# A change to a kernel

A Trainium2 kernel in Tile for eight cores. Each change is traced through the code before it is run; then its result is given, and at the end why.

## The inputs

From the reference program:

~~~python
D_MODEL = 1024
BATCH = 1
SEQ = 512
DEPTH = 1
CHUNK = 64
MIX_WIDTH = D_MODEL
A_HEADS = 8
A_KV_HEADS = 2
A_HEAD_DIM = 64
A_WIDTH = A_HEADS * A_HEAD_DIM
WINDOW = 128
WINDOW_CHUNKS = max(1, round(WINDOW / CHUNK))
B_HEADS = 4
B_KEY_DIM = 128
B_VAL_DIM = 128
B_WIDTH = B_HEADS * B_VAL_DIM
ROPE_BASE = 10000.0
GN_EPS = 1e-5
REL_BUCKETS = 32
REL_MAX_DIST = 128
N_GROUPS = 4
EXPERTS_PER_GROUP = 4
N_EXPERTS = N_GROUPS * EXPERTS_PER_GROUP
TOP_K_IN_GROUP = 2
D_EXPERT = 512
RMS_EPS = 1e-6
IN_SPLITS = [A_WIDTH, A_KV_HEADS * A_HEAD_DIM, A_KV_HEADS * A_HEAD_DIM,
             B_HEADS * B_KEY_DIM, B_HEADS * B_KEY_DIM, B_WIDTH, B_WIDTH]
IN_COLS = sum(IN_SPLITS)
kernel_name = "hymba_swa_sink_retention_hier_moe"
_drawn_inputs = setup_float32
def setup_float32(seed: int = 0) -> dict:
    key = jax.random.key(0)
    ks = jax.random.split(key, 17)
    f = jnp.float32
    nrm = lambda k, shape, s: jax.random.normal(k, shape, f) * s
    return {
        "x": nrm(ks[0], (BATCH, SEQ, D_MODEL), 1.0),
        "norm1_g": 1.0 + nrm(ks[1], (DEPTH, D_MODEL), 0.01),
        "w_in": nrm(ks[2], (DEPTH, D_MODEL, IN_COLS), D_MODEL ** -0.5),
        "attn_sinks": nrm(ks[3], (DEPTH, A_HEADS), 0.5),
        "rel_bias": nrm(ks[4], (REL_BUCKETS, A_HEADS), 0.5),
        "ret_gn_g": 1.0 + nrm(ks[5], (DEPTH, B_WIDTH), 0.01),
        "w_out": nrm(ks[6], (DEPTH, MIX_WIDTH, D_MODEL), MIX_WIDTH ** -0.5),
        "norm2_g": 1.0 + nrm(ks[7], (DEPTH, D_MODEL), 0.01),
        "router_group_w": nrm(ks[8], (DEPTH, D_MODEL, N_GROUPS), D_MODEL ** -0.5),
        "router_group_b": nrm(ks[9], (DEPTH, N_GROUPS), 0.01),
        "router_expert_w": nrm(ks[10], (DEPTH, D_MODEL, N_EXPERTS), D_MODEL ** -0.5),
        "router_expert_b": nrm(ks[11], (DEPTH, N_EXPERTS), 0.01),
        "w_gate": nrm(ks[12], (DEPTH, N_EXPERTS, D_MODEL, D_EXPERT), D_MODEL ** -0.5),
        "w_up": nrm(ks[13], (DEPTH, N_EXPERTS, D_MODEL, D_EXPERT), D_MODEL ** -0.5),
        "w_down": nrm(ks[14], (DEPTH, N_EXPERTS, D_EXPERT, D_MODEL), D_EXPERT ** -0.5),
        "final_norm_g": 1.0 + nrm(ks[15], (D_MODEL,), 0.01),
    }
def setup_float32(seed=0):
    import zlib
    import numpy as np
    out = dict(_drawn_inputs(seed))
    spreads = {}
    factors = {'norm1_g': 3.044,
     'attn_sinks': 64.0,
     'ret_gn_g': 5.344,
     'norm2_g': 4.455,
     'router_group_b': 36.768,
     'router_expert_b': 16.765,
     'final_norm_g': 32.846}
    for name, (base, spread) in spreads.items():
        noise = np.random.default_rng([zlib.crc32(name.encode()), seed]).standard_normal(out[name].shape)
        drawn = base * np.exp(spread * noise) if base else spread * noise
        out[name] = __import__('jax').numpy.asarray(drawn.astype(out[name].dtype))
    for name, factor in factors.items():
        out[name] = (out[name] * factor).astype(out[name].dtype)
    return out
def setup_inputs():
    return {k: jnp.asarray(v).astype(jnp.bfloat16) for k, v in setup_float32(0).items()}
~~~

## The kernel

This version passes the check below. Parts that the changes do not touch are left out, as marked.

~~~python
import math
import numpy as np
from concourse import mybir
import concourse.bass as bass
F32 = mybir.dt.float32
BF = mybir.dt.bfloat16
I32 = mybir.dt.int32
ALU = mybir.AluOpType
ACT = mybir.ActivationFunctionType
AX = mybir.AxisListType
CORES = ("core_a", "core_b", "hbm")
CAP = 96
ROWS = 16
G8 = [list(range(8))]
def input_shard_spec():
    return {
        "w_gate": (None, CORES, None, None),
        "w_up": (None, CORES, None, None),
        "w_down": (None, CORES, None, None),
    }
def _bucket(rel):
    n = np.abs(rel)
    large = 8 + (
        np.log(np.maximum(n, 1).astype(np.float32) / np.float32(8))
        / np.float32(math.log(16))
        * np.float32(8)
    ).astype(np.int32)
    large = np.minimum(large, 15)
    return np.where(rel > 0, 16, 0) + np.where(n < 8, n, large)
def _tables():
    import ml_dtypes
    bf = ml_dtypes.bfloat16
    t = {}
    inv = (10000.0 ** (-np.arange(64, dtype=np.float32) / np.float32(64))).astype(np.float32)
    ang = (np.arange(512, dtype=np.float32)[:, None] * inv[None]).astype(np.float32)
    cos, sin = np.cos(ang.astype(np.float64)), np.sin(ang.astype(np.float64))
    half_tab = np.concatenate([cos, -sin, sin], axis=1).astype(np.float32)
    m = np.arange(128)[:, None]
    n = np.arange(128)[None, :]
    rot = np.stack([half_tab[256 * (c % 2) : 256 * (c % 2) + 256].reshape(2, 128, 192).transpose(1, 0, 2) for c in range(8)])
    dec = np.zeros((4, 128, 128), np.float32)
    col = np.zeros((8, 128, 7), np.float32)
    for c in range(8):
        h, half = c // 2, c % 2
# ... lines 45 to 48 left out
        col[c, :, 1] = g**-256.0
        col[c, :, 2] = 16 * (np.arange(128) // 16)
        for i in range(2):
            loc = 128 * i + np.arange(128.0)
            col[c, :, 3 + i] = g ** (255.0 - loc)
            col[c, :, 5 + i] = g ** (loc + 1.0) * 128.0**-0.5
    t["rot"] = rot
    t["dec"] = dec
    t["col"] = col
    rel = np.arange(-191, 128)
    t["onehot"] = (np.arange(32)[:, None] == _bucket(rel)[None, :]).astype(bf)
    q = 127 - np.arange(128)[:, None]
    cc = np.arange(192)[None, :]
    jw = cc - 64 * (q // 64)
    amask = np.zeros((2, 128, 2, 192), np.float32)
    amask[:] = np.where((jw >= 0) & (jw < 128), 0.0, -1e30)[None, :, None, :]
    amask[0, :, 0, 0:64] = -1e30
    t["amask"] = amask.astype(bf)
    p = np.arange(128)
    c32 = np.zeros((128, 256), np.float32)
    c32[:, 0:128] = np.eye(128)
    c32[:, 128:192] = p[:, None] % 64 == np.arange(64)[None, :]
    c32[:, 192:256] = 1.0
    t["c32"] = c32
    t["ij"] = np.concatenate([np.eye(128), np.eye(128)[::-1]], axis=1).astype(bf)
    cb = np.zeros((128, 960), np.float32)
    same = p[:, None] // 16 == p[None, :] // 16
    cb[:, 0:128] = same & (p[:, None] < p[None, :])
    cb[:, 768:896] = same
    q64 = np.arange(64)
    cb[0:64, 896:960] = (q64[:, None] // 32 == q64[None, :] // 32) & (q64[:, None] < q64[None, :])
    cb[:, 128:256] = p[:, None] < p[None, :]
    cb[:, 256:384] = 1.0
    cb[:, 384:512] = p[None, :]
    for a in range(4):
        for b in range(16):
            cb[np.arange(8) * 16 + b, 512 + a * 64 + a * 16 + b] = 1.0
    t["cb"] = cb.astype(bf)
    return t
def kernel(tc, ins, outs):
    nc = tc.nc
    pid = nc.partition_id()
    T = {k: nc.inline_tensor(v, name="tab_" + k) for k, v in _tables().items()}
    scr = nc.dram_tensor("bias_scratch", [8 * 319], BF, kind="Internal")
# ... lines 93 to 95 left out
    V, S, P, PE = nc.vector, nc.scalar, nc.gpsimd, nc.tensor
    from contextlib import ExitStack
    with ExitStack() as es:
        cp = es.enter_context(tc.sbuf_pool(name="cp", bufs=1))
        wp = es.enter_context(tc.sbuf_pool(name="wp", bufs=2))
        def T1(shape, dt, name, tag=None):
            return cp.tile(shape, dt, name=name, tag=tag or name)
        def after(inst, other, sync=False):
            kind = mybir.DependencyClass.Sync if sync else mybir.DependencyClass.NoSync
            name = other if isinstance(other, str) else other.ins.name
            tc.add_manual_dep(inst.ins, name, mybir.DependencyInfo(kind, mybir.DependencyReason.DATA), reason="order")
        half = pid % 2
        duo = pid // 2
        def pinned(eng):
            last = [None]
            class Pin:
                def __getattr__(self, op):
                    f = getattr(eng, op)
                    def call(*args, **kw):
                        inst = f(*args, **kw)
                        if last[0] is not None:
                            after(inst, last[0])
                        last[0] = inst
                        return inst
                    return call
            return Pin()
        PE, V, S, P = pinned(nc.tensor), pinned(nc.vector), pinned(nc.scalar), pinned(nc.gpsimd)
        ij = T1([128, 256], BF, "ij")
        xt = T1([128, 3, 1024], BF, "xt", "s0")
        g8 = [T1([8, 128], BF, f"g8{i}") for i in range(2)]
        oh = T1([32, 319], BF, "oh")
        rb = T1([32, 8], BF, "rb")
        nc.sync.dma_start(out=xt[:, 1, :], in_=x[bass.ds(256 * half, 128), :])
        nc.sync.dma_start(out=xt[0:64, 0, :], in_=x[bass.ds(192 * half, 64), :])
        nc.scalar.dma_start(out=ij[:], in_=T["ij"][:, :])
        for i, name in enumerate(("norm1_g", "norm2_g")):
            nc.scalar.dma_start(out=g8[i][:], in_=ins[name][0].rearrange("(k p) -> k p", p=128))
        nc.scalar.dma_start(out=oh[:], in_=T["onehot"][:, :])
        nc.scalar.dma_start(out=rb[:], in_=ins["rel_bias"][:, :])
        nc.sync.dma_start(out=xt[:, 2, :], in_=x[bass.ds(256 * half + 128, 128), :])
        win = T1([128, 8, 768], BF, "win", "s3")
        wv = w_in.rearrange("(k p) c -> p k c", p=128)
        def load_win(src, dst, n):
            return nc.sync.dma_start(out=win[:, :, dst : dst + n], in_=wv[:, :, bass.ds(src, n)])
        rot = T1([128, 2, 192], F32, "rot")
        load_win(1280 + 128 * duo, 0, 128)
        load_win(1792 + 128 * duo, 128, 128)
        nc.sync.dma_start(out=rot[:], in_=T["rot"][bass.ds(pid, 1)].rearrange("o p t c -> (o p) t c"))
        c32 = T1([128, 256], F32, "c32")
        nc.sync.dma_start(out=c32[:], in_=T["c32"][:, :])
        load_win(768 + 128 * duo, 256, 128)
        load_win(2304 + 128 * duo, 640, 128)
        load_win(512 + 64 * (pid // 4), 512, 64)
        load_win(640 + 64 * (pid // 4), 576, 64)
        load_qa = load_win(128 * duo, 384, 128)
        ident = c32[:, 0:128]
        col = T1([128, 7], F32, "col")
        nc.gpsimd.dma_start(out=col[:], in_=T["col"][bass.ds(pid, 1)].rearrange("o p c -> (o p) c"))
        sinkb = T1([128, 2], BF, "sinkb")
        nc.gpsimd.dma_start(out=sinkb[:], in_=ins["attn_sinks"][0:1, bass.ds(2 * duo, 2)].partition_broadcast(128))
        dec = T1([128, 128], F32, "dec")
        nc.gpsimd.dma_start(out=dec[:], in_=T["dec"][bass.ds(duo, 1)].rearrange("o m n -> (o m) n"))
        gnb = T1([128, 128], BF, "gnb")
        nc.gpsimd.dma_start(out=gnb[:], in_=ins["ret_gn_g"][0:1, bass.ds(128 * duo, 128)].partition_broadcast(128))
        amask = T1([128, 2, 192], BF, "amask")
        nc.gpsimd.dma_start(out=amask[:], in_=T["amask"][bass.ds(half, 1)].rearrange("o p t c -> (o p) t c"))
        identb = ij[:, 0:128]
        mhalf = T1([128, 4], F32, "mhalf")
        V.memset(mhalf[:], -0.5)
        def rsqrt(o, i, eps):
            V.tensor_scalar(o, i, eps, None, ALU.add)
            return P.tensor_tensor(o, o, mhalf[0 : o.shape[0], 0 : o.shape[1]], ALU.pow)
        def prsqrt(o, i, eps):
            P.tensor_scalar(o, i, eps, None, ALU.add)
            return P.tensor_tensor(o, o, mhalf[0 : o.shape[0], 0 : o.shape[1]], ALU.pow)
        fp_ctx = tc.psum_pool(name="fp", bufs=4)
        fp = fp_ctx.__enter__()
        pj_ctx = tc.psum_pool(name="pjp", bufs=4)
        pjp = pj_ctx.__enter__()
        def PS(shape, name, dt=F32):
            return fp.tile(shape, dt, name=name, tag="a")
        def PJ(name):
            return pjp.tile([128, 512], F32, name=name, tag="pj")
# ... lines 179 to 184 left out
        def idle(n):
            for _ in range(n):
                PE.matmul(wps[:], lhsT=zt[:, 0:128], rhs=zt[:], start=True, stop=True)
        idle(4)
        g12 = T1([128, 16], F32, "g12")
# ... lines 190 to 196 left out
        fps = PS([2, 319], "fps")
        PE.matmul(fps[:], lhsT=rbd[:], rhs=oh[:], start=True, stop=True)
        fsb = T1([2, 319], BF, "fsb")
        S.activation(fsb[:], fps[:], ACT.Copy, scale=8.0)
        hk = T1([128, 2, 192], BF, "hk")
        for h in range(2):
# ... lines 203 to 207 left out
        junk = wp.tile([128, 1024], BF, name="junk")
        V.scalar_tensor_tensor(junk[:], xt[:, 1, :], 1.0, xt[:, 1, :], ALU.mult, ALU.mult, accum_out=ssq[:, 1:2])
        junk = wp.tile([128, 1024], BF, name="junk")
        V.scalar_tensor_tensor(junk[:], xt[:, 2, :], 1.0, xt[:, 2, :], ALU.mult, ALU.mult, accum_out=ssq[:, 2:3])
        xh = T1([128, 8, 320], BF, "xh", "s1")
        xl = T1([128, 8, 320], BF, "xl", "s2")
        toks = (slice(0, 64), slice(64, 192), slice(192, 320))
        pk = [PJ("pk0"), PJ("pk1")]
        def part(out, t, k, c0, c1):
            for n, src in enumerate((xh, xl)):
                PE.matmul(out, lhsT=src[:, k, toks[t]], rhs=win[:, k, c0:c1], start=k == 0 and n == 0, stop=k == 7 and n == 1)
        def proj(out, t, c0, c1):
            for k in range(8):
                part(out, t, k, c0, c1)
        def turned(k):
            tp = PS([128, 320], "tp")
            ks_ = slice(128 * k, 128 * k + 128)
            PE.matmul(tp[:, 64:192], lhsT=xt[:, 1, ks_], rhs=identb, start=True, stop=True)
            PE.matmul(tp[:, 0:64], lhsT=xt[:, 0, ks_], rhs=identb[:, 0:64], start=True, stop=True)
            PE.matmul(tp[:, 192:320], lhsT=xt[:, 2, ks_], rhs=identb, start=True, stop=True)
            S.activation(xh[:, k, :], tp[:], ACT.Copy, scale=g1[:, k : k + 1])
            V.scalar_tensor_tensor(xl[:, k, :], tp[:], g1[:, k : k + 1], xh[:, k, :], ALU.mult, ALU.subtract)
        for k in range(3):
# ... lines 231 to 241 left out
        junk = wp.tile([128, 1024], BF, name="junk")
        S.activation(junk[0:64], xt[0:64, 0, :], ACT.Square, accum_out=ssq[0:64, 0:1])
        dg = T1([128, 320], F32, "dg")
        for t in range(2):
# ... lines 246 to 256 left out
        def rotate(dst, src, r, tab):
            ta = wp.tile([128, 128], F32, name="ta")
            tb = wp.tile([128, 128], F32, name="tb")
            V.scalar_tensor_tensor(
                ta[:].rearrange("p (u c) -> p u c", u=2), src.rearrange("p (u c) -> p u c", u=2), r,
                tab[:, 0:64].unsqueeze(1).to_broadcast([128, 2, 64]), ALU.mult, ALU.mult,
            )
            V.scalar_tensor_tensor(tb[:, 0:64], src[:, 64:128], r, tab[:, 64:128], ALU.mult, ALU.mult)
            V.scalar_tensor_tensor(tb[:, 64:128], src[:, 0:64], r, tab[:, 128:192], ALU.mult, ALU.mult)
            V.tensor_tensor(dst, ta[:], tb[:], ALU.add)
        for t in range(2):
            r = rs1[:, t + 1 : t + 2]
            rotate(rk[:, t, :], pk[t][:, 0:128], rkq[:, t : t + 1], rot[:, t, :])
            pv = PJ("pv")
            proj(pv[:, 0:128], t + 1, 128, 256)
            S.activation(vt[:, t, :], pv[:, 0:128], ACT.Copy, scale=r)
        prsqrt(rs1[0:64, 0:1], ssq[0:64, 0:1], 1024e-6)
        P.tensor_scalar(dg[0:64, toks[0]], identb[0:64, 0:64], rs1[0:64, 0:1], None, ALU.mult)
# ... lines 275 to 279 left out
        lst0 = PS([128, 128], "lst0")
        PE.matmul(lst0[:], lhsT=rk[:, 0, :], rhs=vt[:, 0, :], start=True, stop=True)
        l0g = T1([128, 128], F32, "l0g")
        S.activation(l0g[:], lst0[:], ACT.Copy, scale=col[:, 1:2])
        rall = T1([128, 8, 128], F32, "rall", "s4")
        ag = tc.collective(replica_groups=G8, shared_outs=[rall[:]], sems=1)
        cc = ag.__enter__()
        inc = cc.remote_dma_broadcast_einops(rall[:], lsum[:], remote_sem=cc.sems[0], repeat="R p f -> S p R f")
        trig_state = cc.last_trigger.ins.name
        cc.wait_inc(cc.sems[0], inc, acquire=[rall[:]])
        ag.__exit__(None, None, None)
        SP = pinned(nc.sync)
        after(load_qa, trig_state, True)
        late = []
        def later(out, in_):
            i = SP.dma_start(out=out, in_=in_)
            after(i, load_qa)
            late.append(i)
# ... lines 298 to 300 left out
        rbb = T1([64, 20], BF, "rbb")
        cb = T1([128, 960], BF, "cb")
        gfb = T1([64, 512], BF, "gfb")
        gfv = ins["final_norm_g"].rearrange("(h d) -> h d", h=2)
# ... lines 305 to 309 left out
        def load_wo(k):
            later(wo[:, k : k + 2], wov[:, k : k + 2])
        load_wo(4)
        load_wo(6)
        for t in range(2):
            for hf in range(2):
                p0 = 32 * t + 16 * hf
                later(xo[p0 : p0 + 16, :], x[bass.ds(256 * hf + 128 * t + 16 * pid, 16), :])
        load_wo(0)
        later(rwb[:, :, 0:4], ins["router_group_w"][0].rearrange("(k p) e -> p k e", p=128))
        later(rwb[:, :, 4:20], ins["router_expert_w"][0].rearrange("(k p) e -> p k e", p=128))
        later(cb[:], T["cb"][:, :])
        load_wo(2)
        later(rbb[:, 0:4], ins["router_group_b"][0:1, :].partition_broadcast(64))
# ... lines 324 to 327 left out
        def load_moe(e, w, src, n):
            v = ins[src][0, e].rearrange("(k p) f -> p k f", p=128)
            for q in range(2):
                later(w[:, e, n * q : n * q + n], v[:, n * q : n * q + n])
# ... lines 332 to 336 left out
        def ret_query(t):
            pq = PJ("pq")
            proj(pq[:, 0:128], t + 1, 256, 384)
            rotate(rq[:, t, :], pq[:, 0:128], rkq[:, 2 + t : 3 + t], rot[:, t, :])
# ... lines 341 to 345 left out
        for t in range(2):
            P.tensor_tensor(hm[:, t], hk[:], amask[:, t, :].unsqueeze(1).to_broadcast([128, 2, 192]), ALU.add)
        nsink = T1([128, 2], F32, "nsink")
        P.tensor_scalar(nsink[:], sinkb[:], -1.0, None, ALU.mult)
        ptl = [T1([128, 2, 256], F32, f"pt{t}") for t in range(2)]
        rr = T1([128, 2, 128], F32, "rr")
        P.tensor_scalar(rr[:, 0, :], rall[:, bass.ds(2 * duo, 1), :].rearrange("p o f -> p (o f)"), col[:, 0:1], None, ALU.mult)
        P.tensor_tensor(rr[:, 1, :], l0g[:], rr[:, 0, :], ALU.add)
        P.memset(ptl[1][:, :, 0:64], 0.0)
        def to_T(dst, src):
            tt = PS([128, 128], "tt")
            PE.transpose(tt[:], src, ident)
            S.copy(dst, tt[:])
        sds, zbs, sms, pts, vgs = [], [], [], [], []
        def att_scores(t):
            c = slice(128 * t, 128 * t + 128)
            sa = [PS([128, 192], f"sa{h}") for h in range(2)]
            for h in range(2):
                PE.matmul(sa[h][:], lhsT=ij[:, 128:256], rhs=hm[:, t, h], start=True, stop=False)
            for h in range(2):
                hp_ = slice(64 * h, 64 * h + 64)
                PE.matmul(sa[h][:], lhsT=aqT[hp_, c], rhs=(ak2 if h else kv)[hp_, 128 * t : 128 * t + 192], start=False, stop=True)
            return sa
        def ret_scores(t):
            sp_ = PJ("sps")[:, 0:128]
            PE.matmul(sp_, lhsT=kT[:, t, :], rhs=qT[:, t, :], start=True, stop=True)
            sd = T1([128, 128], F32, f"sd{t}")
            V.tensor_tensor(sd[:], sp_, dec[:], ALU.mult)
            sds.append(sd)
        def softmax(t, sa):
            sm = T1([128, 16], F32, f"sm{t}")
            for h in range(2):
                V.tensor_reduce(sm[:, h : h + 1], sa[h][:], AX.X, ALU.max)
            V.scalar_tensor_tensor(sm[:, 2:4], sm[:, 0:2], -0.125, nsink[:], ALU.mult, ALU.min)
            for h in range(2):
                S.activation(ptl[t][:, h, 64:256], sa[h][:], ACT.Exp, bias=sm[:, 2 + h : 3 + h], scale=0.125, accum_out=sm[:, 4 + h : 5 + h])
            V.tensor_tensor(sm[:, 6:8], sm[:, 2:4], nsink[:], ALU.subtract)
            S.activation(sm[:, 8:10], sm[:, 6:8], ACT.Exp)
            sms.append(sm)
        def prob_turn(t):
            k0 = 64 if t == 0 else 0
            pT = [PS([128, 2, 128], f"pT{i}") for i in range(2)]
            for h in range(2):
                PE.transpose(pT[0][0 : 128 - k0, h, :], ptl[t][:, h, k0:128], ident)
            for h in range(2):
                PE.transpose(pT[1][:, h, :], ptl[t][:, h, 128:256], ident)
            return pT
        def prob_copy(t, pT):
            kk = 64 if t == 0 else 128
            sm = sms[t]
            pTs = T1([128, 2, 2, 128], F32, f"pTs{t}")
            S.copy(pTs[0:kk, 0], pT[0][0:kk])
            V.tensor_copy(pTs[:, 1], pT[1][:])
            V.tensor_tensor(sm[:, 10:12], sm[:, 4:6], sm[:, 8:10], ALU.add)
            V.reciprocal(sm[:, 12:14], sm[:, 10:12])
            pts.append(pTs)
        def gate(t):
            vg = PJ("vg")
            proj(vg[:, 0:128], t + 1, 640, 768)
            vgs.append(vg)
        ops = []
        def ret_out_mm(t):
            o_ps = PJ("ops")[:, 0:128]
            PE.matmul(o_ps, lhsT=sds[t][:], rhs=vt[:, t, :], start=True, stop=False)
            PE.matmul(o_ps, lhsT=qT[:, t, :], rhs=rr[:, t, :], start=False, stop=True)
            ops.append(o_ps)
# ... lines 412 to 414 left out
        def ret_stat():
            for t in range(2):
                V.bn_stats(st[:, t], ops[t])
                V.bn_aggr(mv[:, t], st[:, t])
            prsqrt(rv[:], mv[:, :, 1], 1e-5)
        def ret_gate(t):
            th = T1([128, 128], F32, f"th{t}")
            S.activation(th[:], vgs[t][:, 0:128], ACT.Tanh, scale=rh[:, t : t + 1])
            gt = T1([128, 128], F32, f"gt{t}")
            V.scalar_tensor_tensor(gt[:], vgs[t][:, 0:128], rs1[:, t + 1 : t + 2], gn[:], ALU.mult, ALU.mult)
            V.scalar_tensor_tensor(th[:], th[:], 1.0, gt[:], ALU.add, ALU.mult)
            return th, gt
        def ret_mul(t, th, gt):
            V.scalar_tensor_tensor(gt[:], ops[t], mv[:, t, 0:1], th[:], ALU.subtract, ALU.mult)
        def ret_snd(t, gt):
            S.activation(snd[:, 1, t, :], gt[:], ACT.Copy, scale=rv[:, t : t + 1])
        def att_out(t):
            ya = PS([128, 2, 64], "ya")
            kk = 128 if t else 64
            for h in range(2):
                PE.matmul(ya[:, h, :], lhsT=pts[t][0:kk, 0, h, :], rhs=va[0:kk, t, :], start=True, stop=False)
                PE.matmul(ya[:, h, :], lhsT=pts[t][:, 1, h, :], rhs=va[:, t + 1, :], start=False, stop=True)
            for h in range(2):
                S.activation(snd[:, 0, t, 64 * h : 64 * h + 64], ya[:, h, :], ACT.Copy, scale=sms[t][:, 12 + h : 13 + h])
        aqk = [None, None]
        def queries(t):
            aqk[t] = PJ("aqk")
            feature_major(aqk[t][:, 0:128], 384, 64 + 128 * t, 192 + 128 * t)
            V.tensor_tensor(aqT[:, 128 * t : 128 * t + 128], aqk[t][:, 0:128], rbc[:, 64 + 128 * t : 192 + 128 * t], ALU.mult)
        def feature_major(out, w0, c0, c1):
            for k in range(8):
                for n, src in enumerate((xh, xl)):
                    PE.matmul(out, lhsT=win[:, k, w0 : w0 + 128], rhs=src[:, k, c0:c1], start=k == 0 and n == 0, stop=k == 7 and n == 1)
        def keys_values(t):
            c0, c1 = (0, 192) if t == 0 else (192, 320)
            p = aqk[t][:, 128 : 128 + c1 - c0]
            feature_major(p, 512, c0, c1)
            V.tensor_tensor(kv[:, c0:c1], p, rbc[:, c0:c1], ALU.mult)
            P.tensor_copy(ak2[64:128, c0:c1], kv[0:64, c0:c1])
        def deliver(sem, b, t):
            inc = cc.remote_dma_broadcast_einops(
                rcv[:, b, t], snd[:, b, t], remote_sem=cc.sems[sem], rearrange="R (S b) f -> S (R b) f", sizes={"b": 16}
            )
            cc.wait_inc(cc.sems[sem], inc, acquire=[rcv[:, b, t]])
            return cc.last_trigger.ins.name
        va_pss = []
        def values():
            va_ps = PJ("vaps")[:, 0:192].rearrange("p (t c) -> p t c", t=3)
            for t in range(3):
                PE.transpose(va_ps[0 : 64 if t == 0 else 128, t, :], kv[64:128, toks[t]], c32[64:128, 128:192])
            va_pss.append(va_ps)
        def copy_values():
            va_ps = va_pss[0]
            S.copy(va[0:64, 0, :], va_ps[0:64, 0, :])
            S.copy(va[:, 1:3, :], va_ps[:, 1:3, :])
# ... lines 470 to 503 left out
        ag = tc.collective(replica_groups=G8, shared_outs=[rcv[:]], sems=4)
        cc = ag.__enter__()
        x1p = []
        def opened(g):
            x1p.append(PJ("x1p"))
            p = x1p[g][:, 0:128].rearrange("p (d c) -> p d c", d=2)
            PE.matmul(x1p[g][:], lhsT=zt[:, 0:128], rhs=zt[:], start=True, stop=False)
            for dd in range(2):
                PE.matmul(p[:, dd], lhsT=xo[:, col_of(g, dd)], rhs=identb[:, 0:64], start=False, stop=False)
        def col_of(g, dd):
            return slice(128 * (2 * g + dd), 128 * (2 * g + dd) + 128)
        mm = T1([128, 8, 2, 64], BF, "mm")
        mT = [None, None]
        def turn_mixed(b):
            mT[b] = PS([128, 2, 128], "mT")
            for t in range(2):
                PE.transpose(mT[b][:, t, :], rcv[:, b, t, :], ident)
        def split_mixed(b):
            src = mT[b][:].rearrange("p t (j c) -> p t j c", c=32)
            hi = mm[:, 4 * b : 4 * b + 4, 0].rearrange("p k (t c) -> p t k c", t=2)
            lo = mm[:, 4 * b : 4 * b + 4, 1].rearrange("p k (t c) -> p t k c", t=2)
            S.copy(hi, src)
            V.tensor_tensor(lo, src, hi, ALU.subtract)
# ... lines 527 to 530 left out
        def mixed_by(g, b):
            p = x1p[g][:, 0:128].rearrange("p (d c) -> p d c", d=2)
            for dd in range(2):
                for kk in range(4 * b, 4 * b + 4):
                    for n in range(2):
                        PE.matmul(
                            p[:, dd], lhsT=wo[:, kk, col_of(g, dd)], rhs=mm[:, kk, n], start=False,
                            stop=b == 0 and dd == 1 and kk == 3 and n == 1,
                        )
# ... lines 540 to 565 left out
        def take(g):
            V.tensor_copy(x1T[:, 2 * g : 2 * g + 2], x1ps[g])
            return S.activation(sq[:, 2 * g : 2 * g + 2], x1T[:, 2 * g : 2 * g + 2], ACT.Square)
        def weigh(g):
            ds_ = slice(2 * g, 2 * g + 2)
            V.tensor_tensor(x1g[:, ds_], x1T[:, ds_], g2[:, ds_].unsqueeze(2).to_broadcast([128, 2, 64]), ALU.mult)
        def turn_back(g):
            for d in range(2 * g, 2 * g + 2):
                c = 128 * (d % 4)
                PE.transpose(ptps[g // 2][:, c : c + 128], x1g[:, d, :], identb)
        def logits(g):
            for d in range(2 * g, 2 * g + 2):
                PE.matmul(ss_ps, lhsT=sq[:, d, :], rhs=cb[:, 256:257], start=d == 0, stop=d == 7)
            for d in range(2 * g, 2 * g + 2):
                i = PE.matmul(lg_ps, lhsT=x1T[:, d, :], rhs=rw[:, d, :], start=d == 0, stop=d == 7)
            return i
        for g in range(3):
            mixed_by(g, 0)
# ... lines 584 to 595 left out
        turn_back(3)
        last_lg = PE.matmul(x1p[0][0:1, 0:1], lhsT=zt[:, 0:1], rhs=zt[:, 0:1], start=True, stop=True)
        rt = T1([64, 16], F32, "rt")
        V.tensor_scalar(rt[:, 1:2], ss_ps, 1024e-6, None, ALU.add)
        S.copy(pay[:, 512:1024], ptps[1][:])
        pj_ctx.__exit__(None, None, None)
        fp_ctx.__exit__(None, None, None)
        ps = es.enter_context(tc.psum_pool(name="ps", bufs=4, reuse_waits="tile"))
        pb = es.enter_context(tc.psum_pool(name="pb", bufs=2, reuse_waits="tile"))
        PE, V, S, P = nc.tensor, nc.vector, nc.scalar, nc.gpsimd
        def warm(n, behind, lhsT=None):
            w = ps.tile([128, 512], F32, name="warm", tag="a")
            lhsT = identb if lhsT is None else lhsT
            for _ in range(n):
                i = PE.matmul(w[0 : lhsT.shape[1], :], lhsT=lhsT, rhs=cb[0 : lhsT.shape[0], 0:512], start=True, stop=True)
                if behind is not None:
                    after(i, behind)
        P.tensor_tensor(rt[:, 1:2], rt[:, 1:2], mhalf[0:64, 0:1], ALU.pow)
        al = T1([128, 2, 4, 512], BF, "al", "s2")
        al2 = T1([128, 4, 20], F32, "al2")
        pay2 = T1([64, 20], F32, "pay2")
        P.memset(pay2[:], 0.0)
        ag = tc.collective(replica_groups=G8, shared_outs=[al[:], al2[:]], sems=3)
        cc = ag.__enter__()
        for hf in range(2):
            inc0 = cc.remote_dma_broadcast_einops(
                al[:, hf], pay[:, 512 * hf : 512 * hf + 512], remote_sem=cc.sems[hf], repeat="R (a b) c -> S (R b) a c", sizes={"b": 16}
            )
        trig_x1 = cc.last_trigger.ins.name
        lg = T1([64, 20], F32, "lg")
        RV = pinned(nc.vector)
        RV.scalar_tensor_tensor(lg[:], lg_ps, rt[:, 1:2], rbias[:], ALU.mult, ALU.add)
        rtb = T1([64, 1], BF, "rtb")
        P.tensor_copy(rtb[:], rt[:, 1:2])
# ... lines 630 to 635 left out
        RV.tensor_tensor(
            em[:].rearrange("p (g e) -> p g e", g=4), lg[:, 4:20].rearrange("p (g e) -> p g e", g=4),
            pen[:].unsqueeze(2).to_broadcast([64, 4, 4]), ALU.add,
        )
        eg = T1([64, 4], F32, "eg")
        i_eg = S.activation(eg[:], lg[:, 0:4], ACT.Exp, bias=rt[:, 3:4], accum_out=rt[:, 4:5])
        after(i_eg, last_sq)
        v8 = T1([64, 8], F32, "v8")
# ... lines 644 to 651 left out
        exm = T1([64, 16], F32, "exm")
        RV.scalar_tensor_tensor(exm[:], em[:], v8[:, 1:2], ex[:], ALU.is_ge, ALU.mult, accum_out=rt[:, 6:7])
        RV.reciprocal(rt[:, 7:8], rt[:, 6:7])
        RV.tensor_scalar(pay2[:, 0:16], exm[:], rt[:, 7:8], rt[:, 8:9], ALU.mult, ALU.mult)
        inc1 = cc.remote_dma_broadcast_einops(
            al2[:], pay2[:], remote_sem=cc.sems[2], repeat="R (a b) c -> S (R b) a c", sizes={"b": 16}
        )
        trig_r = cc.last_trigger.ins.name
        for hf in range(2):
            cc.wait_inc(cc.sems[hf], inc0, acquire=[al[:, hf]])
        cc.wait_inc(cc.sems[2], inc1, acquire=[al2[:]])
        ag.__exit__(None, None, None)
        for i, d in enumerate(late):
            if i >= 2:
                after(d, trig_mix if i < 5 else trig_r, True)
        S.activation(rt[:, 9:10], ex[:, 0:1], ACT.Silu)
        x1t = pb.tile([64, 1024], F32, name="x1t", tag="pj")
# ... lines 669 to 673 left out
        after(i_x1b, last_ex)
        gf = T1([64, 512], F32, "gf", "rot")
        after(S.activation(gf[:], gfb[:], ACT.Copy, scale=32.0), i_x1b)
        warm(10, i)
        mk = T1([128, 4, 2], BF, "mk")
        V.tensor_scalar(mk[:], al2[:, :, bass.ds(2 * pid, 2)], 0.0, None, ALU.is_gt)
        cwb = T1([128, 4, 2], BF, "cwb")
        P.tensor_copy(cwb[:], al2[:, :, bass.ds(2 * pid, 2)])
        pos_ps = ps.tile([128, 4, 2], F32, name="posps", tag="a")
        PE.matmul(pos_ps[:], lhsT=cb[:, 128:256], rhs=mk[:], start=True, stop=False)
        for s in range(3):
            n = 3 - s
            PE.matmul(
                pos_ps[:, s + 1 : 4, :], lhsT=cb[:, 256:384], rhs=mk[:, s : s + 1, :].to_broadcast([128, n, 2]), start=False, stop=s == 2
            )
        pm = T1([128, 4, 2], F32, "pm")
        V.tensor_scalar(pm[:], mk[:], -4096.0, 4096.0, ALU.mult, ALU.add)
        V.tensor_tensor(pm[:], pm[:], pos_ps[:], ALU.add)
        mp = es.enter_context(tc.sbuf_pool(name="mp", bufs=1))
        PE, V, S, P = pinned(nc.tensor), pinned(nc.vector), pinned(nc.scalar), pinned(nc.gpsimd)
        def select(base, C, pool):
            sel = pool.tile([128, 4, 2, C], BF, name="sel")
            pmb = pm
            if base:
                pmb = pool.tile([128, 4, 2], F32, name="pmb")
                V.tensor_scalar(pmb[:], pm[:], float(-base), None, ALU.add)
            for e in range(2):
                for a in range(4):
                    V.tensor_scalar(sel[:, a, e, :], cb[:, 384 : 384 + C], pmb[:, a, e : e + 1], al2[:, a, 16:17], ALU.is_equal, ALU.mult)
            return sel, pmb
        def gather(sel, C, pool):
            hg = pool.tile([128, 2, 8, C], BF, name="hg")
            for e in range(2):
                for q in range(2):
                    hp = ps.tile([128, 4, C], F32, name="hp", tag="a")
# ... lines 709 to 713 left out
                    if q:
                        V.tensor_copy(hg[:, e, 4:8, :], hp[:])
                    else:
                        S.copy(hg[:, e, 0:4, :], hp[:])
            return hg
        def hidden(e, hg, C, pool):
            gu = pb.tile([128, 2, 4, 128], F32, name="gu", tag="pj")
            for i, w in enumerate((wg, wu)):
                for f in range(4):
                    for k in range(8):
                        PE.matmul(
                            gu[:, i, f, 0:C], lhsT=w[:, e, k, 128 * f : 128 * f + 128], rhs=hg[:, e, k, :], start=k == 0, stop=k == 7
                        )
            sg = pool.tile([128, 4, C], BF, name=f"sg{e}")
            S.activation(sg[:], gu[:, 0, :, 0:C], ACT.Silu)
            ac = pool.tile([128, 4, C], BF, name=f"ac{e}")
            V.tensor_tensor(ac[:], gu[:, 1, :, 0:C], sg[:], ALU.mult)
            return ac
        def down(e, h, yp, ac):
            for f in range(4):
                PE.matmul(yp[:], lhsT=ac[:, f, :], rhs=wd[:, e, f, 512 * h : 512 * h + 512], start=f == 0, stop=f == 3)
# ... lines 735 to 738 left out
        mkp = mk16[:].rearrange("p a (r e) -> p a r e", e=2)
        P.tensor_tensor(mu16[:], mkp[:, :, :, 0], mkp[:, :, :, 1], ALU.add)
        P.tensor_scalar(mu16[:], mu16[:], 1.0, None, ALU.min)
        mu = T1([128, 4], BF, "mu")
        P.tensor_tensor(mu[:], mk[:, :, 0], mk[:, :, 1], ALU.add)
        P.tensor_scalar(mu[:], mu[:], 1.0, None, ALU.min)
        rid = T1([128, 4], F32, "rid")
        P.tensor_scalar(rid[:], mu[:], -4096.0, 4096.0, ALU.mult, ALU.add)
        own = T1([64, 8], F32, "own")
        ownb = T1([64, 8], BF, "ownb")
        pv = pay2[:, 0:16].rearrange("p (r e) -> p r e", e=2)
        P.tensor_tensor(own[:], pv[:, :, 0], pv[:, :, 1], ALU.add)
        P.tensor_scalar(ownb[:], own[:], 0.0, None, ALU.is_gt)
        P.tensor_scalar(own[:], ownb[:], -4096.0, 4096.0, ALU.mult, ALU.add)
        w = ps.tile([128, 512], F32, name="warm", tag="a")
        for _ in range(3):
            PE.matmul(w[:], lhsT=identb, rhs=cb[:, 0:512], start=True, stop=True)
        hg = gather(sel, CAP, mp)
        rk_ps = ps.tile([128, 48], F32, name="rkps", tag="a")
        ru, rn, ro = rk_ps[:, 0:4], rk_ps[:, 16:32], rk_ps[0:64, 32:40]
        PE.matmul(ru, lhsT=cb[:, 0:128], rhs=mu[:], start=True, stop=False)
        for t in range(2):
            PE.matmul(ru[:, 2 * t + 1 : 2 * t + 2], lhsT=cb[:, 768:896], rhs=mu[:, 2 * t : 2 * t + 1], start=False, stop=t == 1)
        for t in range(2):
            for a in range(2):
                PE.matmul(rn[:, 8 * t : 8 * t + 8], lhsT=cb[:, 768:896], rhs=mu16[:, 2 * t + a, :], start=a == 0, stop=a == 1)
        PE.matmul(ro, lhsT=cb[0:64, 896:960], rhs=ownb[:], start=True, stop=True)
        V.scalar_tensor_tensor(rid[:], ru, col[:, 2:3], rid[:], ALU.add, ALU.add)
        V.tensor_tensor(own[:], own[:], ro, ALU.add)
        over = T1([128, 16], BF, "over")
        V.tensor_scalar(over[:], rn, float(ROWS), 1024.0, ALU.is_gt, ALU.mult)
        D = T1([128, 4, 128], BF, "D")
        for a in range(4):
            P.tensor_scalar(D[:, a, :], cb[:, 384:512], rid[:, a : a + 1], None, ALU.is_equal)
        cm = T1([64, 8, 16], BF, "cm")
        V.tensor_tensor(
            cm[:], own[:].unsqueeze(2).to_broadcast([64, 8, 16]), cb[0:64, 384:400].unsqueeze(1).to_broadcast([64, 8, 16]), ALU.is_equal
        )
        acs = [hidden(0, hg, CAP, mp)]
        cnt_ps = ps.tile([128, 32], F32, name="cntps", tag="a")
        for a in range(4):
            PE.matmul(cnt_ps[:, 0:16], lhsT=cb[:, 256:384], rhs=mk16[:, a, :], start=a == 0, stop=a == 3)
        PE.matmul(cnt_ps[:, 16:32], lhsT=cb[:, 256:384], rhs=over[:], start=True, stop=True)
        cnt = T1([128, 1], I32, "cnt")
        V.tensor_reduce(cnt[:], cnt_ps[:], AX.X, ALU.max)
        ws_ps = ps.tile([CAP, 2], F32, name="wsps", tag="a")
        for e in range(2):
            for a in range(4):
                PE.matmul(ws_ps[:, e : e + 1], lhsT=sel[:, a, e, :], rhs=cwb[:, a, e : e + 1], start=a == 0, stop=a == 3)
        wsl = T1([CAP, 2], F32, "wsl")
        V.tensor_copy(wsl[:], ws_ps[:])
        sc_ps = ps.tile([CAP, 2, 2, 128], F32, name="scps", tag="a")
        for e in range(2):
            for t in range(2):
                for a in range(2):
                    PE.matmul(sc_ps[:, e, t, :], lhsT=sel[:, 2 * t + a, e, :], rhs=D[:, 2 * t + a, :], start=a == 0, stop=a == 1)
        sc = mp.tile([CAP, 2, 2, 128], BF, name="sc")
        V.tensor_copy(sc[:], sc_ps[:])
        ct_ps = ps.tile([128, 64], BF, name="ctps", tag="a")
        PE.transpose(ct_ps[:], cm[:].rearrange("p r b -> p (r b)"), identb[0:64, 0:64])
        ct = T1([128, 64], BF, "ct")
        V.tensor_copy(ct[:], ct_ps[:])
        acs.append(hidden(1, hg, CAP, mp))
        ys = mp.tile([CAP, 2, 2, 512], BF, name="ys")
        for e in range(2):
            for h in range(2):
                yp = ps.tile([CAP, 512], F32, name="yp", tag="a")
                down(e, h, yp, acs[e])
                if h:
                    V.tensor_scalar(ys[:, e, 1], yp[:], wsl[:, e : e + 1], None, ALU.mult)
                else:
                    S.activation(ys[:, e, 0], yp[:], ACT.Copy, scale=wsl[:, e : e + 1])
        Y = T1([128, 2, 1024], BF, "Y", "s4")
        for t in range(2):
            for h in range(2):
                yo = ps.tile([128, 512], F32, name="yo", tag="a")
                for e in range(2):
                    PE.matmul(yo[:], lhsT=sc[:, e, t, :], rhs=ys[:, e, h], start=e == 0, stop=e == 1)
                if h:
                    V.tensor_copy(Y[:, t, 512:1024], yo[:])
                else:
                    S.copy(Y[:, t, 0:512], yo[:])
        ov = out.rearrange("(u t p) d -> p t u d", p=128, u=2)
        def finish(t, cc, sems, terms, oa, rf, of, ob, fr):
            zp = ps.tile([64, 512], F32, name="zp", tag="a")
            for h in range(2):
                z = zp[32 * h : 32 * h + 32, :]
                PE.matmul(z, lhsT=identb[0:64, 32 * t : 32 * t + 32], rhs=x1b[:, 512 * h : 512 * h + 512], start=True, stop=False)
                for i, (w, y) in enumerate(terms(h)):
                    PE.matmul(z, lhsT=w, rhs=y, start=False, stop=i == len(terms(h)) - 1)
            junk = wp.tile([128, 1024], BF, name="junk")
            S.activation(junk[0:64, 0:512], zp[:], ACT.Square, accum_out=fr[:, t, 0:1])
            V.tensor_tensor(ob[:, t], zp[:], gf[:], ALU.mult)
            sizes = {"h": 2, "b": 16}
            inc_r = cc.remote_dma_broadcast_einops(
                rf[:, t, 0:4], fr[:, t, 0:1], remote_sem=sems[0], repeat="R (h a b) c -> S (R b) (h a c)", sizes=sizes
            )
            inc_o = cc.remote_dma_broadcast_einops(oa[:, t], ob[:, t], remote_sem=sems[1], repeat="R (h a b) c -> S (R b) (h a) c", sizes=sizes)
            cc.wait_inc(sems[0], inc_r, acquire=[rf[:, t, 0:4]])
            cc.wait_inc(sems[1], inc_o, acquire=[oa[:, t]])
        def store(t, oa, rf, of):
            r2 = T1([128, 2], F32, f"r2{t}")
            P.tensor_scalar(r2[:], rf[:, t, 0:2], 1024e-6, None, ALU.add)
            P.tensor_tensor(r2[:], r2[:], rf[:, t, 2:4], ALU.add)
            P.tensor_tensor(r2[:], r2[:], mhalf[:, 0:2], ALU.pow)
            for a in range(2):
                for h in range(2):
                    if a and h:
                        S.activation(of[:, t, a, h], oa[:, t, 2 * h + a], ACT.Copy, scale=r2[:, a : a + 1])
                    else:
                        V.tensor_scalar(of[:, t, a, h], oa[:, t, 2 * h + a], r2[:, a : a + 1], None, ALU.mult)
                nc.sync.dma_start(out=ov[:, t, a, :], in_=of[:, t, a].rearrange("p h c -> p (h c)"))
        def last_tiles(n):
            oa = T1([128, 2, 4, 512], BF, f"oa{n}", "s3")
            rf = T1([128, 2, 16], F32, f"rf{n}", "rf")
            of = T1([128, 2, 2, 2, 512], BF, f"of{n}", "s0")
            ob = T1([64, 2, 512], BF, f"ob{n}", "pt1")
            fr = T1([64, 2, 16], F32, f"fr{n}", "fr")
            return oa, rf, of, ob, fr
        yr = T1([128, 2, 1024], BF, "yr", "s1")
        tiles = last_tiles(0)
        ag = tc.collective(replica_groups=G8, shared_outs=[yr[:], tiles[0][:], tiles[1][:]], sems=6)
        cc = ag.__enter__()
        for t in range(2):
            inc = cc.remote_dma_broadcast_einops(yr[:, t], Y[:, t], remote_sem=cc.sems[t], rearrange="R (S b) c -> S (R b) c", sizes={"b": 16})
        for t in range(2):
            cc.wait_inc(cc.sems[t], inc, acquire=[yr[:, t]])
        for t in range(2):
            finish(t, cc, cc.sems[2 + 2 * t : 4 + 2 * t], lambda h: [(ct[:, 32 * t : 32 * t + 32], yr[:, t, 512 * h : 512 * h + 512])], *tiles)
        ag.__exit__(None, None, None)
        for t in range(2):
            store(t, *tiles[:3])
        PE, V, S, P = nc.tensor, nc.vector, nc.scalar, nc.gpsimd
        nmax = nc.values_load(cnt[0:1, 0:1], min_val=0, max_val=1 << 20)
        with tc.If(nmax > CAP):
            Yov = T1([128, 2, 4, 512], BF, "Yov", "wo")
            cw = T1([128, 4, 2], F32, "cw")
            with tc.sbuf_pool(name="mo", bufs=1) as mo:
                P.tensor_copy(cw[:], al2[:, :, bass.ds(2 * pid, 2)])
                for _ in range(2):
                    P.tensor_tensor(cw[:], cw[:], al2[:, :, 16:17].to_broadcast([128, 4, 2]), ALU.mult)
                def block(b):
                    C = 128
                    sel, pmb = select(b, C, mo)
                    selw = mo.tile([128, 4, 2, C], BF, name="selw")
                    for e in range(2):
                        for a in range(4):
                            P.tensor_scalar(selw[:, a, e, :], cb[:, 384 : 384 + C], pmb[:, a, e : e + 1], cw[:, a, e : e + 1], ALU.is_equal, ALU.mult)
                    hg = gather(sel, C, mo)
                    acs = [hidden(e, hg, C, mo) for e in range(2)]
                    scp = ps.tile([C, 2, 4, 128], BF, name="scp", tag="a")
# ... lines 890 to 892 left out
                    scd = mo.tile([C, 2, 4, 128], BF, name="scd")
                    V.tensor_copy(scd[:], scp[:])
                    yd = mo.tile([C, 2, 2, 512], BF, name="yd")
                    for e in range(2):
                        for h in range(2):
                            yp = ps.tile([C, 512], F32, name="yp", tag="a")
                            down(e, h, yp, acs[e])
                            V.tensor_copy(yd[:, e, h], yp[:])
                    for h in range(2):
                        for a in range(4):
                            yo = ps.tile([128, 512], F32, name="yo", tag="a")
                            for e in range(2):
                                PE.matmul(yo[:], lhsT=scd[:, e, a, :], rhs=yd[:, e, h], start=e == 0, stop=e == 1)
                            if b:
                                V.tensor_tensor(Yov[:, h, a], yo[:], Yov[:, h, a], ALU.add)
                            else:
                                V.tensor_copy(Yov[:, h, a], yo[:])
                    if b + C < 512:
                        with tc.If(nmax > b + C):
                            block(b + C)
                block(0)
            yr2 = T1([128, 2, 4, 512], BF, "yr2", "s1")
            with tc.collective(replica_groups=G8, shared_outs=[yr2[:]], sems=2) as cc:
                for h in range(2):
                    inc = cc.remote_dma_broadcast_einops(
                        yr2[:, h], Yov[:, h], remote_sem=cc.sems[h], rearrange="R (S b) a c -> S (R b) a c", sizes={"b": 16}
                    )
                for h in range(2):
                    cc.wait_inc(cc.sems[h], inc, acquire=[yr2[:, h]])
            tiles = last_tiles(1)
            ag = tc.collective(replica_groups=G8, shared_outs=[tiles[0][:], tiles[1][:]], sems=4)
            cc = ag.__enter__()
            for t in range(2):
                finish(
                    t, cc, cc.sems[2 * t : 2 * t + 2],
                    lambda h: [(cb[:, 512 + 64 * a + 32 * t : 544 + 64 * a + 32 * t], yr2[:, h, a, :]) for a in (2 * t, 2 * t + 1)], *tiles,
                )
            ag.__exit__(None, None, None)
            for t in range(2):
                store(t, *tiles[:3])
~~~

## The check

Each version is built for the chip and then run in the instruction-level simulator with its race detector on. The run must end, and the outputs must be finite and agree with the reference within bounds. A version can fail by a data race, a semaphore race, a deadlock, NaN or inf, wrong values, a read of memory that it has not written, or a refusal by the build. The simulator fills memory that was never written with NaN and refuses most reads of bytes that still belong to an earlier tile. Tile gives a tile its slot at its first write; tiles of one tag take their slots in the order in which the code first writes them, while other ready work may be reordered; a deadlock over slots is found when the kernel is built.

## Change 1, to the kernel above

~~~diff
--- before.py
+++ after.py
@@ -2,6 +2,7 @@
 import numpy as np
 from concourse import mybir
 import concourse.bass as bass
+from concourse.replica_groups import get_cc_xor_peer_info
 F32 = mybir.dt.float32
 BF = mybir.dt.bfloat16
 I32 = mybir.dt.int32
@@ -65,10 +66,12 @@
     amask[0, :, 0, 0:64] = -1e30
     t["amask"] = amask.astype(bf)
     p = np.arange(128)
-    c32 = np.zeros((128, 256), np.float32)
+    c32 = np.zeros((128, 384), np.float32)
     c32[:, 0:128] = np.eye(128)
     c32[:, 128:192] = p[:, None] % 64 == np.arange(64)[None, :]
     c32[:, 192:256] = 1.0
+    c32[:, 256:320] = p[:, None] % 32 == np.arange(64)[None, :] % 32
+    c32[:, 320] = 1024e-6 / 64
     t["c32"] = c32
     t["ij"] = np.concatenate([np.eye(128), np.eye(128)[::-1]], axis=1).astype(bf)
     cb = np.zeros((128, 960), np.float32)
@@ -141,7 +144,7 @@
         load_win(1280 + 128 * duo, 0, 128)
         load_win(1792 + 128 * duo, 128, 128)
         nc.sync.dma_start(out=rot[:], in_=T["rot"][bass.ds(pid, 1)].rearrange("o p t c -> (o p) t c"))
-        c32 = T1([128, 256], F32, "c32")
+        c32 = T1([128, 384], F32, "c32")
         nc.sync.dma_start(out=c32[:], in_=T["c32"][:, :])
         load_win(768 + 128 * duo, 256, 128)
         load_win(2304 + 128 * duo, 640, 128)
@@ -818,56 +821,56 @@
                     V.tensor_copy(Y[:, t, 512:1024], yo[:])
                 else:
                     S.copy(Y[:, t, 0:512], yo[:])
-        ov = out.rearrange("(u t p) d -> p t u d", p=128, u=2)
-        def finish(t, cc, sems, terms, oa, rf, of, ob, fr):
+        ov = out.rearrange("(a t r b) (h c) -> t h a b r c", a=2, t=2, r=8, h=2)
+        def finish(t, terms, ob):
             zp = ps.tile([64, 512], F32, name="zp", tag="a")
+            nf = ps.tile([64, 1], F32, name="nf", tag="a")
+            PE.matmul(nf[:], lhsT=c32[0:64, 192:256], rhs=c32[0:64, 320:321], start=True, stop=False)
             for h in range(2):
                 z = zp[32 * h : 32 * h + 32, :]
                 PE.matmul(z, lhsT=identb[0:64, 32 * t : 32 * t + 32], rhs=x1b[:, 512 * h : 512 * h + 512], start=True, stop=False)
                 for i, (w, y) in enumerate(terms(h)):
                     PE.matmul(z, lhsT=w, rhs=y, start=False, stop=i == len(terms(h)) - 1)
             junk = wp.tile([128, 1024], BF, name="junk")
-            S.activation(junk[0:64, 0:512], zp[:], ACT.Square, accum_out=fr[:, t, 0:1])
-            V.tensor_tensor(ob[:, t], zp[:], gf[:], ALU.mult)
-            sizes = {"h": 2, "b": 16}
-            inc_r = cc.remote_dma_broadcast_einops(
-                rf[:, t, 0:4], fr[:, t, 0:1], remote_sem=sems[0], repeat="R (h a b) c -> S (R b) (h a c)", sizes=sizes
-            )
-            inc_o = cc.remote_dma_broadcast_einops(oa[:, t], ob[:, t], remote_sem=sems[1], repeat="R (h a b) c -> S (R b) (h a) c", sizes=sizes)
-            cc.wait_inc(sems[0], inc_r, acquire=[rf[:, t, 0:4]])
-            cc.wait_inc(sems[1], inc_o, acquire=[oa[:, t]])
-        def store(t, oa, rf, of):
-            r2 = T1([128, 2], F32, f"r2{t}")
-            P.tensor_scalar(r2[:], rf[:, t, 0:2], 1024e-6, None, ALU.add)
-            P.tensor_tensor(r2[:], r2[:], rf[:, t, 2:4], ALU.add)
-            P.tensor_tensor(r2[:], r2[:], mhalf[:, 0:2], ALU.pow)
-            for a in range(2):
-                for h in range(2):
-                    if a and h:
-                        S.activation(of[:, t, a, h], oa[:, t, 2 * h + a], ACT.Copy, scale=r2[:, a : a + 1])
-                    else:
-                        V.tensor_scalar(of[:, t, a, h], oa[:, t, 2 * h + a], r2[:, a : a + 1], None, ALU.mult)
-                nc.sync.dma_start(out=ov[:, t, a, :], in_=of[:, t, a].rearrange("p h c -> p (h c)"))
-        def last_tiles(n):
-            oa = T1([128, 2, 4, 512], BF, f"oa{n}", "s3")
-            rf = T1([128, 2, 16], F32, f"rf{n}", "rf")
-            of = T1([128, 2, 2, 2, 512], BF, f"of{n}", "s0")
-            ob = T1([64, 2, 512], BF, f"ob{n}", "pt1")
-            fr = T1([64, 2, 16], F32, f"fr{n}", "fr")
-            return oa, rf, of, ob, fr
+            fr = T1([64, 16], F32, f"fr{t}")
+            S.activation(junk[0:64, 0:512], zp[:], ACT.Square, accum_out=fr[:, 0:1])
+            PE.matmul(nf[:], lhsT=c32[0:64, 256:320], rhs=fr[:, 0:1], start=False, stop=True)
+            P.tensor_tensor(fr[:, 8:9], nf[:], mhalf[0:64, 0:1], ALU.pow)
+            V.scalar_tensor_tensor(ob[:, t], zp[:], fr[:, 8:9], gf[:], ALU.mult, ALU.mult)
+        def store(t, oa):
+            for h in range(2):
+                for a in range(2):
+                    p0 = 32 * h + 16 * a
+                    (nc.scalar if h else nc.sync).dma_start(out=ov[t, h, a], in_=oa[p0 : p0 + 16, t])
+        def last_tiles():
+            return T1([64, 2, 8, 512], BF, "oa", "s3"), T1([64, 2, 512], BF, "ob", "pt1")
         yr = T1([128, 2, 1024], BF, "yr", "s1")
-        tiles = last_tiles(0)
-        ag = tc.collective(replica_groups=G8, shared_outs=[yr[:], tiles[0][:], tiles[1][:]], sems=6)
+        oa, ob = last_tiles()
+        ag = tc.collective(replica_groups=G8, shared_outs=[yr[:], oa[:]], sems=4)
         cc = ag.__enter__()
         for t in range(2):
             inc = cc.remote_dma_broadcast_einops(yr[:, t], Y[:, t], remote_sem=cc.sems[t], rearrange="R (S b) c -> S (R b) c", sizes={"b": 16})
         for t in range(2):
             cc.wait_inc(cc.sems[t], inc, acquire=[yr[:, t]])
         for t in range(2):
-            finish(t, cc, cc.sems[2 + 2 * t : 4 + 2 * t], lambda h: [(ct[:, 32 * t : 32 * t + 32], yr[:, t, 512 * h : 512 * h + 512])], *tiles)
+            finish(t, lambda h: [(ct[:, 32 * t : 32 * t + 32], yr[:, t, 512 * h : 512 * h + 512])], ob)
+            for arm in tc.SwitchCoreId([mybir.EngineType.Pool]):
+                rank = arm.logical % 8
+                if rank:
+                    peer = get_cc_xor_peer_info(arm.logical, rank, node_id_4=arm.node_id_4)
+                    cc.remote_dma(
+                        oa[:, t, rank], ob[:, t], remote_sem=cc.sems[2 + t], pid=peer.peer_pid, routing_id=peer.peer_routing_id,
+                        dma_engine_mask=peer.peer_dma_mask,
+                    )
+                else:
+                    n = 0
+                    for r in range(1, 8):
+                        n += bin(get_cc_xor_peer_info(arm.logical + r, r, node_id_4=arm.node_id_4).peer_dma_mask).count("1")
+                    cc.wait_inc(cc.sems[2 + t], n, acquire=[oa[:, t]])
+            V.tensor_copy(oa[:, t, 0], ob[:, t])
         ag.__exit__(None, None, None)
         for t in range(2):
-            store(t, *tiles[:3])
+            store(t, oa)
         PE, V, S, P = nc.tensor, nc.vector, nc.scalar, nc.gpsimd
         nmax = nc.values_load(cnt[0:1, 0:1], min_val=0, max_val=1 << 20)
         with tc.If(nmax > CAP):
@@ -919,14 +922,13 @@
                     )
                 for h in range(2):
                     cc.wait_inc(cc.sems[h], inc, acquire=[yr2[:, h]])
-            tiles = last_tiles(1)
-            ag = tc.collective(replica_groups=G8, shared_outs=[tiles[0][:], tiles[1][:]], sems=4)
-            cc = ag.__enter__()
+            oa, ob = last_tiles()
             for t in range(2):
-                finish(
-                    t, cc, cc.sems[2 * t : 2 * t + 2],
-                    lambda h: [(cb[:, 512 + 64 * a + 32 * t : 544 + 64 * a + 32 * t], yr2[:, h, a, :]) for a in (2 * t, 2 * t + 1)], *tiles,
-                )
-            ag.__exit__(None, None, None)
+                finish(t, lambda h: [(cb[:, 512 + 64 * a + 32 * t : 544 + 64 * a + 32 * t], yr2[:, h, a, :]) for a in (2 * t, 2 * t + 1)], ob)
+            with tc.collective(replica_groups=G8, shared_outs=[oa[:]], sems=2) as cc:
+                for t in range(2):
+                    inc = cc.remote_dma_broadcast_einops(oa[:, t], ob[:, t], remote_sem=cc.sems[t], repeat="R p c -> S p R c")
+                for t in range(2):
+                    cc.wait_inc(cc.sems[t], inc, acquire=[oa[:, t]])
             for t in range(2):
-                store(t, *tiles[:3])
+                store(t, oa)
~~~

### Trace

1. The diff, hunk by hunk.
 - Import: `get_cc_xor_peer_info`.
 - `_tables`: `c32` widens from 256 to 384 columns. Columns 256:320 get a mod-32 match matrix, and column 320 gets 1024e-6/64.
 - SBUF tile `c32` becomes [128, 384] F32, with the same DMA.
 - `ov` becomes a view indexed by t, h, a.
 - `finish` gains PSUM tile `nf` [64, 1] (pool `ps`, tag "a"), two matmuls into it, a new `fr{t}`, a Pool `pow` and a Vector scale into `ob`. It loses both broadcasts and both waits.
 - `store` loses its arithmetic and becomes four DMAs from `oa`.
 - `last_tiles` now gives `oa` on tag "s3" and `ob` on tag "pt1".
 - The main collective has 4 semaphores and a `SwitchCoreId` exchange by XOR peer.
 - The overflow branch calls `finish` first, then one collective with 2 semaphores.

2. Table and tile `c32`. The table is 128 x 384 and so is the tile, and `nc.sync.dma_start(out=c32[:], in_=T["c32"][:, :])` fills all 384 columns. The old readers (`ident`, `c32[64:128, 128:192]`) keep their offsets. The new readers take 192:256, 256:320 and 320:321, all inside. Growth is 512 bytes per partition. `c32[:, 320]` is written by one scalar assignment over 128 rows. Columns 321:384 are zero and unread. This part is closed by the full-width DMA.

3. The arithmetic of `nf`. The first matmul has lhsT `c32[0:64, 192:256]` (64 x 64 ones) and rhs `c32[0:64, 320:321]`, so each of 64 outputs gets 64 * 1024e-6/64 = 1024e-6. The second has the mod-32 matrix as lhsT and `fr[:, 0:1]` as rhs, so output m gets fr[m%32] + fr[m%32+32], the sum of squares over both halves of the token's 1024 columns. In `zp`, row 32h + i holds half h of token i, so the pairing is right. The intended result is (sum + 1024e-6)^-0.5, with `gf` already scaled by 32. The maths agrees with the removed `r2`.

4. The accumulation group in `nf`. The `start=True` matmul and the `start=False` one write the same column and the same 64 partitions. `zp` matmuls run between them, but `zp` and `nf` are two live tiles, so they lie in different banks and the zero region of one cannot clear the other. With bufs=4 on tag "a", two live tiles per `finish` fit: t=0 uses two slots, t=1 two more. Closed by the PSUM tile granularity of one bank.

5. The new `fr`. `fr = T1([64, 16], F32, f"fr{t}")`, column 0 is written by `S.activation(... accum_out=fr[:, 0:1])`, and the matmul reads column 0 only. Column 8 is written by the next Pool instruction before Vector reads it. No unwritten bytes are read here.

6. The Pool instruction, operand by operand: `P.tensor_tensor(fr[:, 8:9], nf[:], mhalf[0:64, 0:1], ALU.pow)`. Which engine is P at this call? The last assignment before `finish` runs in the main path is `PE, V, S, P = pinned(nc.tensor), pinned(nc.vector), pinned(nc.scalar), pinned(nc.gpsimd)`. `Pin.__getattr__` forwards `tensor_tensor` to `nc.gpsimd`, so this is a GpSimd instruction. In the overflow path P is `nc.gpsimd` itself. Python looks P up in the enclosing `kernel` scope, and neither binding is `nc.any`, so Tile has no engine choice to make.

7. Where does its first input live? `nf = ps.tile([64, 1], F32, name="nf", tag="a")` comes from `ps`, which is `tc.psum_pool(name="ps", bufs=4, ...)`. So `nf[:]` is a PSUM operand. Does any line copy it to SBUF first? Between the second `nf` matmul and the Pool instruction there is none. The Trainium skill's PSUM page gives GpSimd neither read nor write access, and says that an op on that engine with a PSUM operand fails the compiler back end's verifier. This is an operand that the hardware rules do not allow.

8. Do printed Pool instructions of the passing code show a permitted exception? The old `store` read `rf`, an SBUF tile, and `rsqrt` and `prsqrt` work in place on `o` after a Vector or Pool add. `prsqrt(rv[:], mv[:, :, 1], ...)` reads `mv`, the output of `bn_aggr`; its allocation is in a left-out part. Router code has `V.tensor_scalar(rt[:, 1:2], ss_ps, ...)` first, with Vector moving `ss_ps` into `rt`, and only then the Pool `pow` on `rt`. The new line leaves out that move. The suspicion stands.

9. Remaining Vector operand check: `V.scalar_tensor_tensor(ob[:, t], zp[:], fr[:, 8:9], gf[:], ...)` has one tensor input from PSUM (`zp`), one from SBUF (`gf`), and an SBUF pointer scalar. Shapes are [64, 512] throughout. It is legal.

10. The exchange. Arms with rank = logical % 8 in 1..7 each send `ob[:, t]` to the XOR peer's `oa[:, t, rank]`. The arm with rank 0 waits for n, the count of mask bits over r = 1..7. Within one core, is rank a loop over all logical ids mapped to that core? Slot r should be filled by the peer self^r, and `store` then reads 16 partitions with r as an axis of `ov`. A switch selects one arm per core, as its name suggests; whether `arm` enumerates cores or offsets decides if each core sends to all seven peers or one. The printed lines do not define `SwitchCoreId`, and XOR-ordered slots against the fixed r order of `ov` would need a permutation that no printed line shows. Under one arm per core, core 1 would send once and only core 0 would wait, which would leave most of `oa` unfilled. This is a serious doubt, but it can only show once the kernel has been built and run.

11. `V.tensor_copy(oa[:, t, 0], ob[:, t])` fills slot 0 with the core's own block, [64, 512] on both sides. For core 0 slot 0 is its own; for core 5 the output row block r=0 would receive core 5's data, unless only core 0's output is looked at. That adds to the doubt of step 10, again at run time.

12. Space: `oa` is 2*8*512*2 = 16384 bytes on "s3", against 12288 for `win`. `ob` is 2048 bytes, equal to `ptl[1]` on "pt1". The old `of` of 8192 bytes leaves "s0", whose other visible user `xt` is 6144 bytes. Growth is small and the total cannot be formed, so no refusal follows from space.

13. Weighing. Steps 10 and 11 hold run-time doubts that turn on unseen definitions. Step 7 holds on every schedule, needs no data, and precedes any run: a GpSimd instruction takes a PSUM tile as input, in both the main path and the overflow path. The forecast is a refusal at build.

Verdict before the run: the build refuses it (chance of passing: 3 in 100).

### Result

The version was refused by the build.

~~~text
ValueError: I-1344 (InstTensorTensor): ins[0], tensor 'nf_1334', is in PSUM, which the Pool engine (nc.gpsimd) cannot read or write, and the compiler refuses it. Issue this instruction on nc.vector or nc.scalar, or give it a tensor in SBUF
~~~

## Trying a fix

Step 7 found this fault: `nf_1334`, the message's ins[0], is the `nf` of `finish`, read by the Pool `pow`. A repair can move it to SBUF first; a Vector copy into `fr[:, 8:9]` follows the router's passing pattern and serves both callers of `finish`.

~~~diff
--- before.py
+++ after.py
@@ -836,5 +836,6 @@
             S.activation(junk[0:64, 0:512], zp[:], ACT.Square, accum_out=fr[:, 0:1])
             PE.matmul(nf[:], lhsT=c32[0:64, 256:320], rhs=fr[:, 0:1], start=False, stop=True)
-            P.tensor_tensor(fr[:, 8:9], nf[:], mhalf[0:64, 0:1], ALU.pow)
+            V.tensor_copy(fr[:, 8:9], nf[:])
+            P.tensor_tensor(fr[:, 8:9], fr[:, 8:9], mhalf[0:64, 0:1], ALU.pow)
             V.scalar_tensor_tensor(ob[:, t], zp[:], fr[:, 8:9], gf[:], ALU.mult, ALU.mult)
         def store(t, oa):
~~~

Vector may read PSUM, and the Pool `pow` then has only SBUF operands, in the in-place form that the router uses. No tile or byte is added. The copy waits for the second `nf` matmul, whose inputs depend on no later Vector work, so the order closes no cycle. The exchange is the remaining risk: cores other than 0 store slots of `oa` that no peer fills, which passes only if those reads and outputs are not checked. Chance of passing: 64 in 100.

The patched version read memory that it had not written, or went out of bounds.

~~~text
concourse.bass_interp.WorkerFailure: Worker process crashed during simulation: 2 (exit code 1), 3 (exit code 1), 4 (exit code 1), 5 (exit code 1), 7 (exit code 1), 8 (exit code 1)
Worker 2 raised RuntimeError: Attempt to read data for sbuf tensor oa_1325 (id: 134) accessed memory that's potentially conflicting with
- win_121 (line 105, id: 12)
(The other workers' errors are in this exception's `raised`, and on stderr.)
~~~

### A second try, on top of the first

The first fault is gone: the build passed, and the exchange fault that it hid now shows. Worker 2 read bytes of `oa_1325` that still belong to `win_121`; both use tag "s3". Workers 2, 3, 4, 5, 7 and 8 failed; the errors of all but worker 2 are cut. In the arms, `arm.logical` xor its own `rank` names the core of rank 0 as every peer, so seven cores send to it and receive nothing. After the join every core fills only slot 0 by `V.tensor_copy`, yet `store` reads slots 0 to 7 on every core. This repair delivers every block to every core, in slot order r of `ov`. The overflow branch's broadcast does this; guarding `store` would leave seven outputs unwritten. Own blocks arrive too, so the slot 0 copy goes.

~~~diff
--- before.py
+++ after.py
@@ -856,18 +856,6 @@
         for t in range(2):
             finish(t, lambda h: [(ct[:, 32 * t : 32 * t + 32], yr[:, t, 512 * h : 512 * h + 512])], ob)
-            for arm in tc.SwitchCoreId([mybir.EngineType.Pool]):
-                rank = arm.logical % 8
-                if rank:
-                    peer = get_cc_xor_peer_info(arm.logical, rank, node_id_4=arm.node_id_4)
-                    cc.remote_dma(
-                        oa[:, t, rank], ob[:, t], remote_sem=cc.sems[2 + t], pid=peer.peer_pid, routing_id=peer.peer_routing_id,
-                        dma_engine_mask=peer.peer_dma_mask,
-                    )
-                else:
-                    n = 0
-                    for r in range(1, 8):
-                        n += bin(get_cc_xor_peer_info(arm.logical + r, r, node_id_4=arm.node_id_4).peer_dma_mask).count("1")
-                    cc.wait_inc(cc.sems[2 + t], n, acquire=[oa[:, t]])
-            V.tensor_copy(oa[:, t, 0], ob[:, t])
+            inc = cc.remote_dma_broadcast_einops(oa[:, t], ob[:, t], remote_sem=cc.sems[2 + t], repeat="R p c -> S p R c")
+            cc.wait_inc(cc.sems[2 + t], inc, acquire=[oa[:, t]])
         ag.__exit__(None, None, None)
         for t in range(2):
~~~

Each sender R now writes slot R of `oa[:, t]` on all eight cores, so all 4096 elements per partition and t are written before `store` reads them. The count is 16 per semaphore, on slots 2 and 3 of four, and `acquire` orders the stores behind it. The layout matches `ov`, and the same pattern already built in the overflow branch. Space is unchanged. What remains is a fault in `store` or the fused scaling that the crash hid. Chance of passing: 87 in 100.

The patched version passed the check.

The passing run confirms both patches together: no Pool operand is left in PSUM, and the reads that stopped the second run now find delivered bytes. The first patch alone already ended the build's refusal; the second was run only on top of it, and the patched version was not run on a chip. The second cures its fault but gives up the XOR exchange to one core, for a full broadcast and its remote writes. The import of `get_cc_xor_peer_info` is now unused and could go too.

## Why change 1 failed

The first of two rules decides the build's refusal; the second decides the run after the first patch. The first is a rule of operands: GpSimd can neither read nor write PSUM, as the message says and the Trainium skill's PSUM page states too. Order and data play no part. The earlier kernel kept it because its `store` worked on `rf`, an SBUF tile, and the router let Vector read `ss_ps` before the Pool `pow`.

The second rule is that a tile's slot brings no data: for most reads, every byte of a tile that a core reads must first have been written as that tile's in that core's memory, by the core itself or by a peer, and bytes that still belong to an earlier tile do not count. A wait announced in one arm of a switch covers the cores that take that arm, and the padding at the join moves a count and no bytes. Before the change, two broadcasts in `finish` pushed to all eight cores, and their waits acquired `rf[:, t, 0:4]` and `oa[:, t]`, which cover what `store` read.

On a chip. The build refuses this version, so no program exists and nothing reaches a chip.

The trace in hindsight. Step 7 decided the build's refusal, with step 6 fixing the engine and step 8 finding the Vector move that the new line lacks.

Step 10's doubt that most of `oa` stays unfilled was a real second fault: once the build passed, the run stopped on a read of `oa`. The step also rightly placed it at run time.

The permutation of step 10 would belong to a full XOR exchange, which these arms do not make. A sender's `rank` is both its XOR offset and its slot, so on the core of rank 0, the only receiver, slot r already holds sender r.

Step 10 is inexact where it says that "only core 0 would wait": only the arm of rank 0 announces the count, but `store` after the join waits on every core, on the others for a count that the join pads.

Step 11 reads slot 0 rightly: on a core other than that of rank 0 it would hold that core's own block where `ov` wants block 0. No run shows this separately, and the patched version removes the copy.

To carry over. When a change moves an elementwise step onto a matmul result, check which engine the name before the call is bound to at that point and which pool each operand's tile came from; where the engine is GpSimd, no input or output may be in PSUM, so a value there must first be moved to SBUF by Vector or Scalar, or the step be issued on one of these engines if it can do it. When an exchange is split into arms by core, list for each core which slots it receives and compare them with what it reads after the join.
